# A change to a kernel

A Trainium2 kernel in raw Bass. Each change is traced through the code before it is run; then its result is given, and at the end why.

## The inputs

From the reference program:

~~~python
D_MODEL = 2048
BATCH = 1
SEQ = 256
DEPTH = 2
CHUNK = 64
N_MIXERS = 2
POOL_WINDOWS = (2, 4, 8, 16)
N_POOL_GROUPS = len(POOL_WINDOWS)
POOL_GROUP_DIM = D_MODEL // N_POOL_GROUPS
HGRN_EXPAND = 128
HGRN_HEADS = D_MODEL // HGRN_EXPAND
HGRN_DK = HGRN_EXPAND
HGRN_DV = D_MODEL // HGRN_HEADS
D_FF = -(-8 * D_MODEL // (3 * 256)) * 256
N_MOD = 6
EPS = 1e-6
kernel_name = 'hybrid_pool_hgrn2_adaln_trunk'
_drawn_inputs = setup_inputs
def setup_inputs(seed: int = 0) -> dict:
    key = jax.random.key(seed)
    ks = jax.random.split(key, 16)
    n_pool = (DEPTH + 1) // 2
    n_hgrn = DEPTH // 2
    D, G = D_MODEL, POOL_GROUP_DIM
    nrm = jax.random.normal
    f32 = jnp.float32
    return {
        'x': nrm(ks[0], (BATCH, SEQ, D), f32),
        'c': nrm(ks[1], (BATCH, D), f32),
        'norm_mix_gain': 1.0 + 0.02 * nrm(ks[2], (DEPTH, D), f32),
        'norm_ffn_gain': 1.0 + 0.02 * nrm(ks[3], (DEPTH, D), f32),
        'w_ada': 0.5 * D ** -0.5 * nrm(ks[4], (DEPTH, D, N_MOD * D), f32),
        'b_ada': 0.02 * nrm(ks[5], (DEPTH, N_MOD * D), f32),
        'pool_w': G ** -0.5 * nrm(ks[6], (n_pool, N_POOL_GROUPS, G, G), f32),
        'pool_scale': 1.0 + 0.02 * nrm(ks[7], (n_pool, D), f32),
        'hgrn_w_in': D ** -0.5 * nrm(ks[8], (n_hgrn, D, 4 * D), f32),
        'hgrn_w_out': D ** -0.5 * nrm(ks[9], (n_hgrn, D, D), f32),
        'hgrn_norm_gain': 1.0 + 0.02 * nrm(ks[10], (n_hgrn, D), f32),
        'hgrn_lb': 1.0 + 0.1 * nrm(ks[11], (DEPTH, D), f32),
        'w_ffn_in': D ** -0.5 * nrm(ks[12], (DEPTH, D, 2 * D_FF), f32),
        'w_ffn_out': D_FF ** -0.5 * nrm(ks[13], (DEPTH, D_FF, D), f32),
        'final_gain': 1.0 + 0.02 * nrm(ks[14], (D,), f32),
    }
def setup_inputs(seed=0):
    import zlib
    import numpy as np
    out = dict(_drawn_inputs(seed))
    spreads = {}
    factors = {'norm_mix_gain': 5.737,
     'norm_ffn_gain': 6.68,
     'pool_scale': 8.0,
     'hgrn_norm_gain': 8.0,
     'hgrn_lb': 3.54,
     'final_gain': 2.781}
    for name, (base, spread) in spreads.items():
        noise = np.random.default_rng([zlib.crc32(name.encode()), seed]).standard_normal(out[name].shape)
        drawn = base * np.exp(spread * noise) if base else spread * noise
        out[name] = __import__('jax').numpy.asarray(drawn.astype(out[name].dtype))
    for name, factor in factors.items():
        out[name] = (out[name] * factor).astype(out[name].dtype)
    return out
~~~

## The kernel

This version passes the check below. Parts that the changes do not touch are left out, as marked.

~~~python
from contextlib import ExitStack
import numpy as np
import concourse.bass as bass
from concourse import mybir
F32 = mybir.dt.float32
F32R = mybir.dt.float32r
BF16 = mybir.dt.bfloat16
ALU = mybir.AluOpType
ACT = mybir.ActivationFunctionType
AXX = mybir.AxisListType.X
P = 128
CH = 512
EPS = 1e-6
WINDOWS = (2, 4, 8, 16)
# ... lines 15 to 20 left out
    def get(self, name):
        return self.n.get(name, 0)
    def tick(self, name, k=1):
        self.n[name] = self.get(name) + k
def due(step, n, first, last):
    return [k for k in range(n) if first + k * (last - first + 1) // n == step]
def build(nc, x, c, norm_mix_gain, norm_ffn_gain, w_ada, b_ada, pool_w, pool_scale, hgrn_w_in,
          hgrn_w_out, hgrn_norm_gain, hgrn_lb, w_ffn_in, w_ffn_out, final_gain, out):
    D = x.shape[2]
    TB = x.shape[1] // P
    S = TB * P
    KD = D // P
    NCH = D // CH
    F = w_ffn_out.shape[1]
    KF = F // P
    NF = F // CH
    HG = CH // P
    HALF = KD // 2
    NL = 3 + len(LEVELS)
    UW = 2 * CH
# ... lines 41 to 48 stand in the diff
    TURN = 5
    HID = TURN + 8
    UPD = 16
    SUM = 3
    LA, LD = 7, 5
    TURN_F, TURN_Q, SELF = 24, 34, 37
    LEVEL = [[40 + 5 * j for j in range(NL - 2)]] * (NCH - 1) + [[40, 43, 46, 52, 55, 61, 64, 70]]
    TURN_OUT = [49, 58, 67]
    OUTPUT = [79] * (NCH - 1) + [74]
    SPAN_G = 4 * KD
    WUPDATE = [34, 39, 55]
    WFIRST = (NCH - 1) * HG
    C_A = NCH
    C_B = C_A + 2 * NA
# ... lines 63 to 71 left out
    A0, B0, H0, W0, IN1, OUT1 = (START[n] for n in (C_A, C_B, C_H, C_WOUT, C_IN1, C_OUT1))
    OUT0 = START[C_OUT0]
    FEATURES_B = A0 + 118
    SH_M, SC_M, G_M, SH_F, SC_F, G_F = range(6)
    HEAD = [(0, SH_M, 0), (0, SC_M, 0), (0, SH_M, 1), (0, SC_M, 1), (0, G_M, 0), (0, G_M, 1), (0, SH_F, 0), (0, SC_F, 0)]
    BEHIND = [((0, SH_F, 1), A0 + 2, A0 + 50, None), ((0, SC_F, 1), A0 + 56, A0 + 106, A0 + 116),
              ((0, G_F, 0), A0 + 118, A0 + 172, None), ((1, SH_M, 0), A0 + 180, A0 + 234, None),
              ((1, SH_M, 1), A0 + 242, A0 + 296, None), ((1, SC_M, 0), A0 + 304, OUT0 + 6, None),
              ((1, SC_M, 1), OUT0 + 14, OUT0 + 68, None), ((0, G_F, 1), OUT0 + 76, OUT0 + 132, OUT0 + 144),
              ((1, SH_F, 0), H0 + 20, H0 + 62, None), ((1, SH_F, 1), H0 + 68, H0 + 110, None),
              ((1, SC_F, 0), H0 + 116, H0 + 158, None), ((1, SC_F, 1), H0 + 164, H0 + 204, None),
              ((1, G_M, 0), H0 + 210, H0 + 246, None), ((1, G_M, 1), H0 + 254, W0 + 32, W0 + 47),
              ((1, G_F, 0), OUT1 - 116, OUT1 - 60, None), ((1, G_F, 1), OUT1 + 46, OUT1 + 84, OUT1 + 110)]
    UNITS = HEAD + [b[0] for b in BEHIND]
# ... lines 86 to 93 stand in the diff
    with ctx:
        def sb(name, shape, dt=F32, where=ctx):
            return where.enter_context(nc.sbuf_tensor(name, shape, dt))
        def sem(name):
            return ctx.enter_context(nc.semaphore(name))
        ones = sb("ones", [P, P])
        cols = sb("cols", [P, P])
        cond = sb("cond", [P, KD])
        mod = sb("mod", [P, 2, 2 * KD])
        gain = sb("gain", [P, KD])
        zero = sb("zero", [P, KD])
        lower = sb("lower", [P, KD])
        upper = sb("upper", [P, KD])
        ssq = sb("ssq", [P, TB, NCH])
# ... lines 108 to 114 stand in the diff
        h_hi = sb("h_hi", [P, KD, S], F32R)
        h_lo = sb("h_lo", [P, KD, S], F32R)
        raw = sb("raw", [P, RAW, 2, CH])
        w_hi = sb("w_hi", [P, SPL, 2, CH], F32R)
        w_lo = sb("w_lo", [P, SPL, 2, CH], F32R)
        ada = sb("ada", [P, ADA, UW])
        acc = sb("acc", [P, UW])
        feat = sb("feat", [P, 2, 2, S])
        gate = sb("gate", [P, 2, CH])
        tok = sb("tok", [P, TB, CH])
        with ExitStack() as pooling:
            pscale = sb("pscale", [P, NCH, CH], where=pooling)
            cond_rows = sb("cond_rows", [P, PE_FOLDS, P], where=pooling)
            padded = sb("padded", [P, HG, PAD + S], where=pooling)
            win = [sb(f"win{i}", [P, HG, PAD + S], where=pooling) for i in range(2)]
            diff = sb("diff", [P, HG, S], where=pooling)
            edge = sb("edge", [P, HG, PAD], where=pooling)
# ... lines 132 to 137 stand in the diff
        with ExitStack() as hgrn:
            fT = sb("fT", [P, HG, S], where=hgrn)
            kT = sb("kT", [P, HG, S], where=hgrn)
            bT = sb("bT", [P, HG, S], where=hgrn)
            qT = sb("qT", [P, HG, S], where=hgrn)
            dec = sb("dec", [P, 2, HG, S], where=hgrn)
            kdec = sb("kdec", [P, 2, HG, S], where=hgrn)
            qdec = sb("qdec", [P, 2, HG, P], where=hgrn)
            sdiag = sb("sdiag", [P, HG, TB, P], where=hgrn)
            scross = sb("scross", [P, HG, P], where=hgrn)
            smask = sb("smask", [P, HG * TB, P // 2], where=hgrn)
            vt = sb("vt", [P, TB, CH], where=hgrn)
            sg = sb("sg", [P, TB, CH], where=hgrn)
            og = sb("og", [P, TB, D], where=hgrn)
            keep = sb("keep", [P, HG * S], BF16, where=hgrn)
            masks = sb("masks", [P, len(LEVELS), P // 2], where=hgrn)
# ... lines 154 to 157 left out
        def bank_use(half, i, what, j=0):
            order = ["f", "q", "s"] + [("l", k) for k in range(NL - 2) if k % 2 == half]
            if i == NCH - 1:
                order = ["f", "q", "s"]
                steps = [(at, ("l", k)) for k, at in enumerate(LEVEL[i]) if k % 2 == half]
                steps += [(at, ("t", k)) for k, at in enumerate(TURN_OUT)]
                order += [x for _, x in sorted(steps)]
            order += ["o", ("t", NCH - 1)]
            return USES_BEFORE[half] + i * (4 + (NL - 2) // 2) + order.index((what, j) if what in "lt" else what) + 1
        USES_BEFORE = (1 + 3 * NCH + NF, 3 * NCH + NF)
        sq = fT[:, :, :].rearrange("p a s -> p (a s)").rearrange("p (t n) -> p t n", t=TB)
        feat_acc = feat[:, :, :, :].rearrange("p a b s -> p (a b s)")
        fgain = ada[:, 0:2].rearrange("p a n -> p (a n)")
        prod = [ctx.enter_context(nc.psum_tensor(f"prod{i}", [P, TB, CH], F32)) for i in range(2)]
        small = [ctx.enter_context(nc.psum_tensor(f"small{i}", [P, CH], F32)) for i in range(2)]
# ... lines 173 to 183 stand in the diff
        stored = sem("stored")
        consts = sem("consts")
        hgrn_consts = sem("hgrn_consts")
        w_used = sem("w_used")
        unit_reduced = sem("unit_reduced")
        small_full = [sem(f"small_full{i}") for i in range(2)]
        hi_ready = sem("hi_ready")
        unit_taken = sem("unit_taken")
        cond_ready = sem("cond_ready")
        lb_exp = sem("lb_exp")
        squared = sem("squared")
        rstd_ready = sem("rstd_ready")
        table_ready = sem("table_ready")
# ... lines 197 to 203 left out
        unit_summed = sem("unit_summed")
# ... lines 205 to 218 left out
        fT_ready = sem("fT_ready")
        b_ready = sem("b_ready")
        arg_ready = sem("arg_ready")
        qk_ready = sem("qk_ready")
        s_masked = sem("s_masked")
        s_ready = sem("s_ready")
        ovar_step = sem("ovar_step")
        ovar_ready = sem("ovar_ready")
        og_ready = sem("og_ready")
        y_ready = sem("y_ready")
        prod_free = [sem(f"prod_free{i}") for i in range(2)]
        small_free = [sem(f"small_free{i}") for i in range(2)]
        def evacuated(eng, chunk):
# ... lines 232 to 237 stand in the diff
            return u - 1 if u < len(HEAD) else max(u, len(HEAD) - 1) if u > len(HEAD) else len(HEAD) - 1
        block = ctx.enter_context(nc.Block())
        @block.sync
        def _(sp):
            t = Tally()
            def load_w(src):
                n = t.get("raw")
                slot = n % RAW
                if n >= RAW:
                    sp.wait_ge(lo_ready, n - RAW + 1)
                sp.dma_start(raw[:, slot], src.rearrange("(a p) n -> p a n", p=P)).then_inc(raw_loaded[slot], 16)
                t.tick("raw")
            def load_ada():
                u, k = t.get("ada") // KD, t.get("ada") % KD
# ... lines 252 to 267 stand in the diff
                    load_ada()
            def load_chunk(src, at, first, n, loaded=0):
                for s in range(n):
                    if s % 2 == 0 and s >= loaded:
                        k = first + s
                        load_w(src[k * P:(k + 2) * P, at:at + CH])
                    for span in SPAN.values():
                        for _ in due(t.get("step"), KD, *span):
                            load_ada()
                    t.tick("step")
            at = 0
            for src in (c, norm_mix_gain, norm_ffn_gain, hgrn_norm_gain, hgrn_lb):
                n = src.shape[0] * KD
                sp.dma_start(rows[at:at + n, :], src.rearrange("l (k p) -> (l k) p", p=P)).then_inc(params_loaded, 16)
                at += n
            load_unit()
            for tb in range(TB):
                sp.dma_start(xs[:, tb], x[0, tb * P:(tb + 1) * P, :]).then_inc(x_loaded, 16)
# ... lines 286 to 293 left out
            sp.dma_start(pscale[:, :, :].rearrange("p a n -> p (a n)"),
# ... lines 295 to 314 left out
                load_chunk(hgrn_w_in[0], i * CH + 3 * D, 0, KD)
                if i + 1 < NCH:
                    load_chunk(hgrn_w_in[0], i * CH + (D + CH), 0, KD)
                    load_chunk(hgrn_w_in[0], i * CH + CH, 0, KD)
            for first, n in ((0, WFIRST), (WFIRST, HG)):
                for half in range(2):
                    load_chunk(hgrn_w_out[0], half * CH, first, n)
            for n in range(2, NCH):
                load_chunk(hgrn_w_out[0], n * CH, 0, KD)
            for j in range(NF):
                for o in range(2):
                    load_chunk(w_ffn_in[1], o * F + j * CH, 0, KD)
            for n in range(NCH):
# ... lines 328 to 334 stand in the diff
                sp.dma_start(out[0, tb * P:(tb + 1) * P, :], xs[:, tb]).then_inc(stored, 16)
            sp.wait_ge(stored, 16 * TB)
        N_CONSTS = 4 + PAD + 1
        N_HGRN_CONSTS = 4 + 2 * len(LEVELS)
        @block.gpsimd
        def _(pool):
            pool.memset(ident[:, :], 0.0).then_inc(consts, 1)
            pool.memset(ones[:, :], 1.0).then_inc(consts, 1)
            pool.memset(zero[:, :], 0.0).then_inc(consts, 1)
            pool.memset(padded[:, :, 0:PAD], 0.0).then_inc(consts, 1)
            for n in range(PAD):
                pool.memset(inv[:, n:n + 1], 1.0 / (n + 1)).then_inc(consts, 1)
            pool.wait_ge(consts, 4 + PAD)
# ... lines 348 to 365 left out
        def _(pe):
# ... lines 367 to 370 left out
            def filled(ins, n):
                ins.then_inc(small_full[n], 1)
                t.tick(f"small{n}")
            def segment(chunk, hi, lo, first, n, after=None, before=None, begin=True, end=True):
# ... lines 375 to 377 left out
                for s in range(n):
                    if before is not None:
                        before(s)
                    g, k = t.get("step"), first + s
                    slot = g // 2 % SPL
                    wh, wl = w_hi[:, slot, g % 2], w_lo[:, slot, g % 2]
                    if g % 2 == 0:
                        pe.wait_ge(lo_ready, g // 2 + 1)
                    for tb in range(TB):
# ... lines 387 to 390 left out
                        mm = pe.matmul(o, lo[:, k, ts], wh, start=False, stop=(end and s == n - 1))
                    if g % 2:
                        mm.then_inc(w_used, 1)
                    t.tick("step")
                    if after is not None:
                        after(s)
                    for u, (_, last) in SPAN.items():
                        if g == last + SUM:
                            reduce_unit(u)
            def product(hi, lo, first=0, after=None, before=None):
                chunk = t.get("chunk")
                segment(chunk, hi, lo, first, STEPS[chunk], after, before)
                t.tick("chunk")
            def h_product(after=None, before=None, first=0):
                product(h_hi, h_lo, first, after, before)
            def multiply_loads(u):
# ... lines 407 to 428 stand in the diff
                    bank(half)
                    for j in range(2):
                        for tb in range(TB):
                            o = (j * TB + tb) * P
                            mm = pe.transpose(small[half][:, o:o + P], block_of(tb, 2 * half + j), ident[:, :])
                    filled(mm, half)
            def turn_tok():
                turn(lambda tb, b: tok[:, tb, b * P:(b + 1) * P])
            def turn_normalised():
                t.tick("tok")
                pe.wait_ge(tok_ready, t.get("tok"))
                turn_tok()
            def turn_hidden(chunk_at):
                evacuated(pe, chunk_at)
                turn_tok()
            def features(k):
                if k == 0:
                    turn_normalised()
                if k % HG == 0 and k // HG + 1 < NCH:
                    turn_normalised()
                if k % 2 == 0:
                    t.tick("h")
                    pe.wait_ge(h_ready, t.get("h"))
# ... lines 452 to 464 stand in the diff
                t.tick("h", 2)
                pe.wait_ge(h_ready, t.get("h"))
                h_product(first=n * HG)
            multiply_loads(4)
            pool_product(0)
            pool_product(1)
            reduce_unit(4)
            multiply_loads(5)
            pool_product(2)
# ... lines 474 to 481 stand in the diff
                if s % 2 == 0:
                    t.tick("h")
                    pe.wait_ge(h_ready, t.get("h"))
            def second_features(_):
                if t.get("step") - 1 in (FEATURES_B + 2, FEATURES_B + 10):
                    turn_normalised()
            for c2 in range(2 * NA):
                h_product(second_features, None if c2 else first_half)
            def second_half(s):
                if s % 2 == 0:
                    t.tick("h")
                    pe.wait_ge(h_ready, t.get("h"))
            for j in range(NF):
# ... lines 495 to 516 left out
            def turn_heads(i, what, block_of, j=0):
                for half in range(2):
                    use = bank_use(half, i, what, j)
                    bank_of(half, use)
                    for b in range(2):
                        for tb in range(TB):
                            o = (b * TB + tb) * P
                            mm = pe.transpose(small[half][:, o:o + P], block_of(tb, 2 * half + b), ident[:, :])
                    mm.then_inc(small_full[half], 1)
            def self_scores(i, k):
# ... lines 527 to 530 left out
                for hd in (2 * k, 2 * k + 1):
                    for blk in range(TB):
                        o = ((hd % 2) * TB + blk) * P
                        ts = slice(blk * P, (blk + 1) * P)
                        mm = pe.matmul(small[k][:, o:o + P], kT[:, hd, ts], qT[:, hd, ts], start=True, stop=True)
                mm.then_inc(small_full[k], 1)
            def level_scores(i, j):
# ... lines 538 to 540 left out
                for hd in range(HG):
                    if j == 0:
                        mm = pe.matmul(small[b][:, hd * P:(hd + 1) * P], kdec[:, b, hd, 0:P], qdec[:, b, hd, :],
                                       start=True, stop=True)
                        continue
                    for blk in range(TB):
                        o = (hd * TB + blk) * H
                        mm = pe.matmul(small[b][:, o:o + H], kdec[:, b, hd, blk * P:(blk + 1) * P],
                                       qdec[:, b, hd, blk * H:(blk + 1) * H], start=True, stop=True)
                mm.then_inc(small_full[b], 1)
            def output(i):
                pe.wait_ge(s_ready, i + 1)
                evacuated(pe, C_H + 4 * i + 2)
                for tb in range(TB):
                    bank_of(tb, bank_use(tb, i, "o"))
                    for hd in range(HG):
# ... lines 557 to 559 left out
                        mm = pe.matmul(small[tb][:, hs], sdiag[:, hd, tb], vt[:, tb, hs], start=(tb == 0), stop=True)
                    mm.then_inc(small_full[tb], 1)
# ... lines 562 to 564 left out
            def recurrence(_):
# ... lines 566 to 585 left out
            for _ in range(4 * NCH - 1):
# ... lines 587 to 591 left out
            for first, n in ((0, WFIRST), (WFIRST, HG)):
                for half in range(2):
                    segment(C_WOUT + half, h_hi, h_lo, first, n, recurrence, None if half else output_features,
                            first == 0, first > 0)
# ... lines 596 to 608 left out
        def _(act):
            t = Tally()
            def hi():
                n = t.get("pair")
                r, slot = n % RAW, n % SPL
# ... lines 614 to 616 left out
                act.activation(w_hi[:, slot], raw[:, r], ACT.Copy).then_inc(hi_ready, 1)
                t.tick("pair")
            def ahead():
                for _ in range(AHEAD // 2):
                    hi()
            def chunk(before=None, done=0):
                for k in range(STEPS[t.get("chunk")]):
# ... lines 624 to 626 left out
                    if before is not None:
                        before(k)
# ... lines 629 to 632 left out
            def take_unit(u):
                layer, section, half = UNITS[u]
                act.wait_ge(unit_reduced, u + 1)
                if is_gate(u):
                    earlier = sum(is_gate(v) for v in range(u))
                    if earlier:
                        act.wait_ge(x_updated, 2 * earlier)
                    act.activation(gate[:, :, :], modp[:, :, :], ACT.Copy).then_inc(unit_taken, 1)
                    return
                at = (KD if section in (SC_M, SC_F) else 0) + half * UB
                act.activation(mod[:, 0 if section < SH_F else 1, at:at + UB], modp[:, 0, 0:UB], ACT.Copy).then_inc(unit_taken, 1)
# ... lines 644 to 654 left out
            def sqrt_table():
                if t.get("table"):
                    act.wait_ge(table_ready, t.get("table"))
                act.activation(spare[:, :], zero[:, 0:1], ACT.Sqrt).then_inc(table_ready, 1)
# ... lines 659 to 666 left out
            def modulate(gains, shifts, n, into=None):
                for half in range(2):
# ... lines 669 to 671 left out
                    for j in range(2):
                        k = n * HG + 2 * half + j
                        dst = feat[:, half, j] if into is None else into[:, 2 * half + j, PAD:]
                        ins = act.activation(dst, small[half][:, j * S:(j + 1) * S], ACT.Identity,
                                             bias=shifts[:, k:k + 1], scale=gains[:, k:k + 1])
                    ins.then_inc(small_free[half], 1)
# ... lines 678 to 689 left out
            act.activation(cond[:, :], cols[:, 0:KD], ACT.Silu).then_inc(cond_ready, 1)
# ... lines 691 to 693 left out
            act.wait_ge(cond_ready, 1)
            for k in range(PE_FOLDS):
                rows_k = act.activation(cond_rows[:, k], ones[:, :], ACT.Identity, bias=zero[:, 0:1], scale=cond[:, k:k + 1])
# ... lines 697 to 709 left out
            for _ in range(HG):
# ... lines 711 to 718 left out
            for _ in range(HG):
# ... lines 720 to 772 left out
            def ffn_out(layer):
# ... lines 774 to 780 left out
                if layer == 0:
# ... lines 782 to 798 left out
            def modulate_output(n):
                for half in range(2):
                    act.wait_ge(small_full[half], bank_use(half, NCH - 1, "t", n))
                    act.wait_ge(h_ready, t.get("h") - 1)
                    for j in range(2):
                        k = n * HG + 2 * half + j
                        ins = act.activation(feat[:, half, j], small[half][:, j * S:(j + 1) * S], ACT.Identity,
                                             bias=zero[:, k:k + 1], scale=cols[:, C_HGAIN + k:C_HGAIN + k + 1])
                    ins.then_inc(small_free[half], 1)
                    t.tick("h")
            def recurrence(_):
# ... lines 810 to 842 left out
            for _ in range(4 * NCH - 1):
# ... lines 844 to 870 left out
        def _(dve):
            t = Tally()
            def lo():
                n = t.get("pair")
                r, slot = n % RAW, n % SPL
                dve.wait_ge(hi_ready, n + 1)
                dve.tensor_tensor(w_lo[:, slot], raw[:, r], w_hi[:, slot], ALU.subtract).then_inc(lo_ready, 1)
                t.tick("pair")
            def ahead():
                for _ in range(AHEAD // 2):
                    lo()
            def chunk(after=None, done=0, before=None):
                for k in range(STEPS[t.get("chunk")]):
                    if before is not None:
                        before(k)
                    if k >= done and k % 2 == 0:
                        lo()
                    if after is not None:
                        after(k)
                    for span in SPAN.values():
                        for _ in due(t.get("step"), KD, *span):
                            fold()
# ... lines 893 to 921 stand in the diff
            def norm_root():
                dve.wait_ge(squared, t.get("sq"))
                dve.tensor_reduce(rstd[:, :], ssq[:, :, :], AXX, ALU.add).then_inc(var_step, 1)
                t.tick("var")
                dve.wait_ge(var_step, t.get("var"))
                dve.tensor_scalar(rstd[:, :], rstd[:, :], 1.0 / D, EPS, ALU.mult, ALU.add).then_inc(var_step, 1)
                t.tick("var")
                dve.wait_ge(var_step, t.get("var"))
                dve.reciprocal(rstd[:, :], rstd[:, :]).then_inc(var_ready, 1)
                t.tick("norm")
            def gains_of(gains, branch, first, n, unit):
                dve.wait_ge(unit_taken, unit + 1)
                dve.scalar_tensor_tensor(gain[:, first:first + n], mod[:, branch, KD + first:KD + first + n], 1.0,
                                         cols[:, gains + first:gains + first + n], ALU.add, ALU.mult).then_inc(gain_ready, 1)
            def norm_prepare(gains, branch, unit):
                gains_of(gains, branch, 0, KD, unit)
                norm_root()
            def normalise(n, turned=0):
# ... lines 940 to 945 left out
                for tb in range(TB):
                    ins = dve.tensor_scalar(tok[:, tb], xs[:, tb, n * CH:(n + 1) * CH], rstd[:, tb:tb + 1], None, ALU.mult)
                ins.then_inc(tok_ready, 1)
# ... lines 949 to 968 left out
            def update(chunk_at, at, gates, unit):
                par = chunk_at % 2
                multiplied(dve, chunk_at)
                dve.wait_ge(unit_taken, unit + 1)
# ... lines 973 to 976 left out
                dve.tensor_tensor(tok[:, :, :], prod[par][:, :, :], term, ALU.mult).then_inc(prod_free[par], 1)
                evacuated(dve, chunk_at)
                xc = xs[:, :, at * CH:(at + 1) * CH]
                dve.tensor_tensor(xc, xc, tok[:, :, :], ALU.add).then_inc(x_updated, 1)
# ... lines 981 to 993 left out
            dve.tensor_tensor(lbt[:, 0], lbt[:, 2], lbt[:, 3], ALU.add).then_inc(lb_ready, 1)
# ... lines 995 to 997 left out
            for l in range(2):
                dve.tensor_tensor(lbt[:, 2 + l], lbt[:, 2 + l], lbt[:, 1], ALU.mult).then_inc(lb_ready, 1)
            dve.wait_ge(lb_ready, 4)
            dve.tensor_tensor(lbt[:, 0], lbt[:, 2], lbt[:, 3], ALU.add).then_inc(lb_ready, 1)
# ... lines 1002 to 1004 left out
            dve.tensor_scalar(upper[:, :], lower[:, :], -1.0, 1.0, ALU.mult, ALU.add).then_inc(lb_ready, 1)
            dve.wait_ge(cond_ready, 1)
            t.tick("sq", NCH * TB)
            def pool_group(n, w, between):
                src, span, lo_end = padded, 1, 1
                def done(ins):
                    ins.then_inc(pool_step, 1)
                    t.tick("pool")
                    between()
                    dve.wait_ge(pool_step, t.get("pool"))
                t.tick("small0")
                t.tick("small1")
                dve.wait_ge(small_free[0], t.get("small0"))
                dve.wait_ge(small_free[1], t.get("small1"))
                while span < w:
                    dst = win[0] if src is not win[0] else win[1]
                    done(dve.tensor_tensor(dst[:, :, lo_end:], src[:, :, lo_end:],
                                           src[:, :, lo_end - span:PAD + S - span], ALU.add))
                    src, span = dst, 2 * span
                    lo_end += span
                h = padded[:, :, PAD:]
                done(dve.scalar_tensor_tensor(diff[:, :, :], src[:, :, PAD:], 1.0 / w, h, ALU.mult, ALU.subtract))
                done(dve.tensor_tensor(edge[:, :, 0:w], src[:, :, PAD:PAD + w],
                                       inv[:, 0:w].unsqueeze(1).to_broadcast([P, HG, w]), ALU.mult))
                done(dve.tensor_tensor(diff[:, :, 0:w], edge[:, :, 0:w], h[:, :, 0:w], ALU.subtract))
                split_h(diff[:, :, :], n * HG, HG).then_inc(h_ready, 2)
            def pool_update(n):
                dve.wait_ge(pscale_loaded, 16)
                dve.wait_ge(unit_taken, 5 + n // 2)
                dve.tensor_tensor(pscale[:, n], pscale[:, n], gate[:, n % 2], ALU.mult).then_inc(pscale_ready, 1)
                dve.wait_ge(pscale_ready, n + 1)
# ... lines 1036 to 1059 stand in the diff
                lo()
            pool_group(2, WINDOWS[2], nothing)
            pool_group(3, WINDOWS[3], fold)
            folds(KD - PE_FOLDS - 7)
            pool_update(0)
            pool_update(1)
# ... lines 1066 to 1085 stand in the diff
                if g == FEATURES_B:
                    gains_of(C_GFFN, 1, HALF, HALF, UNIT[(0, SC_F, 1)])
                    normalise(2)
                if g == FEATURES_B + 8:
                    normalise(3, 1)
                    split_feat(2)
                if g == FEATURES_B + 16:
                    split_feat(3)
            for c2 in range(2 * NA):
                def first_half(k):
                    if k == 0:
                        normalise(1, 1)
                        split_feat(0)
                        split_feat(1)
                chunk(in_a, 0 if c2 else AHEAD, None if c2 else first_half)
            def add_gate(j):
# ... lines 1102 to 1104 left out
                dve.tensor_tensor(tok[:, :, :], prod[0][:, :, :], part_gate[:, j], ALU.add).then_inc(prod_free[0], 1)
            def add_value(j):
                multiplied(dve, C_B + 2 * j + 1)
                pv = part_value[:, j]
                dve.tensor_tensor(pv, prod[1][:, :, :], pv, ALU.add).then_inc(prod_free[1], 1)
                dve.wait_ge(silu_ready, j + 1)
                evacuated(dve, C_B + 2 * j + 1)
                dve.tensor_tensor(tok[:, :, :], tok[:, :, :], pv, ALU.mult).then_inc(hidden_ready, 1)
            def take_value(base, j):
                multiplied(dve, base + 2 * j + 1)
                evacuated(dve, base + 2 * j)
                dve.tensor_tensor(tok[:, :, :], tok[:, :, :], prod[1][:, :, :], ALU.mult).then_inc(prod_free[1], 1)
# ... lines 1117 to 1137 left out
            def ffn_out(layer):
                base = C_OUT1 if layer else C_OUT0
                for n in range(NCH):
                    def in_out(k):
                        if n == 0 and k == LD - 1:
                            take_value(C_IN1 if layer else C_B, NF - 1)
                        if n == 0 and k in (HID, HID + 1):
                            low_hidden(NF - 1, k - HID)
                        if n and k == UPD:
                            update(base + n - 1, n - 1, gate[:, (n - 1) % 2], UNIT[(layer, G_F, (n - 1) // 2)])
                    chunk(in_out)
                if layer == 0:
                    ahead()
                update(base + NCH - 1, NCH - 1, gate[:, 1], UNIT[(layer, G_F, 1)])
# ... lines 1152 to 1154 left out
            def forget(i):
                for half in range(2):
                    dve.wait_ge(small_free[half], bank_use(half, i, "f"))
                for hd in range(HG):
                    ins = dve.tensor_scalar(fT[:, hd], fT[:, hd], upper[:, i * HG + hd:i * HG + hd + 1],
                                            lower[:, i * HG + hd:i * HG + hd + 1], ALU.mult, ALU.add)
                ins.then_inc(fT_ready, 1)
                dve.wait_ge(fT_ready, i + 1)
                dve.tensor_scalar(kT[:, :, :], fT[:, :, :], -1.0, 1.0, ALU.mult, ALU.add)
                dve.tensor_scalar(dec[:, 0], fT[:, :, :], LN_FLOOR, None, ALU.max).then_inc(f_ready, 1)
            def cumulate(i):
                dve.wait_ge(log_ready, i + 1)
                dve.tensor_tensor_scan(bT[:, :, :].rearrange("p a s -> p (a s)"), keep[:, :],
                                       dec[:, 1].rearrange("p a s -> p (a s)"), 0.0, ALU.mult, ALU.add).then_inc(b_ready, 1)
# ... lines 1169 to 1181 left out
            def decayed(i, j):
# ... lines 1183 to 1187 left out
                if j == 0:
                    dve.tensor_tensor(kd[:, :, 0:P], kT[:, :, 0:P], d[:, :, 0:P], ALU.mult)
                    dve.tensor_tensor(qd, qT[:, :, P:], d[:, :, P:], ALU.mult).then_inc(qk_ready, 1)
                    return
                h = LEVELS[j - 1]
                dve.tensor_tensor(b4(kd, h)[:, :, 0], b4(kT[:, :, :], h)[:, :, 0], b4(d, h)[:, :, 0], ALU.mult)
                dve.tensor_tensor(qd.rearrange("p a s -> p (a s)").rearrange("p (n h) -> p n h", h=h),
                                  b4(qT[:, :, :], h)[:, :, 1], b4(d, h)[:, :, 1], ALU.mult).then_inc(qk_ready, 1)
            def self_scores(i, k):
                dve.wait_ge(small_full[k], bank_use(k, i, "s"))
                dve.tensor_tensor(sdiag[:, 2 * k:2 * k + 2].rearrange("p a b s -> p (a b) s"),
                                  small[k][:, :].rearrange("p (n s) -> p n s", s=P),
                                  ident[:, :].unsqueeze(1).to_broadcast([P, 2 * TB, P]), ALU.mult).then_inc(small_free[k], 1)
            def level_scores(i, j):
# ... lines 1202 to 1211 left out
                dve.tensor_tensor(smask[:, :, :], small[bk][:, :].rearrange("p (n s) -> p n s", s=P // 2), m,
                                  ALU.mult).then_inc(small_free[bk], 1)
# ... lines 1214 to 1218 left out
                dve.tensor_tensor(target, target, smask[:, :, :].rearrange("p n s -> p (n s)").rearrange("p (n h) -> p n h", h=h),
                                  ALU.add).then_inc(s_ready if j == NL - 3 else s_masked, 1)
            def output_norm(i):
                dve.wait_ge(osq_ready, TB * (i + 1))
                dve.tensor_reduce(hn[:, :, :].rearrange("p a b -> p (a b)"),
                                  sq.rearrange("p a (b s) -> p (a b) s", s=P), AXX, ALU.add).then_inc(ovar_step, 1)
                dve.wait_ge(ovar_step, 2 * i + 1)
                dve.tensor_scalar(hn[:, :, :], hn[:, :, :], 1.0 / P, EPS, ALU.mult, ALU.add).then_inc(ovar_step, 1)
                dve.wait_ge(ovar_step, 2 * i + 2)
                dve.reciprocal(hn[:, :, :], hn[:, :, :]).then_inc(ovar_ready, 1)
            def output_gate(i):
                dve.wait_ge(orstd_ready, i + 1)
                for tb in range(TB):
                    o = og[:, tb, i * CH:(i + 1) * CH].rearrange("p (b s) -> p b s", s=P)
                    dve.tensor_tensor(o, small[tb][:, :].rearrange("p (b s) -> p b s", s=P),
                                      hn[:, tb].unsqueeze(2).to_broadcast([P, HG, P]), ALU.mult).then_inc(small_free[tb], 1)
# ... lines 1235 to 1238 left out
                dve.tensor_tensor(o, o, sg[:, :, :], ALU.mult).then_inc(og_ready, 1)
# ... lines 1240 to 1244 left out
            def recurrence(_):
# ... lines 1246 to 1273 left out
            for _ in range(4 * NCH - 1):
                chunk(recurrence)
            def in_wout(k):
                recurrence(k)
                for n, at in enumerate(WUPDATE):
                    if t.get("step") == W0 + at:
                        update(C_WOUT + n, n, gate[:, n % 2], UNIT[(1, G_M, n // 2)])
# ... lines 1281 to 1285 left out
            update(C_WOUT + NCH - 1, NCH - 1, gate[:, 1], UNIT[(1, G_M, 1)])
# ... lines 1287 to 1299 left out
            for tb in range(TB):
                dve.scalar_tensor_tensor(xs[:, tb], xs[:, tb], rstd[:, tb:tb + 1], fgain, ALU.mult, ALU.mult).then_inc(y_ready, 1)
_NAMES = ["x", "c", "norm_mix_gain", "norm_ffn_gain", "w_ada", "b_ada", "pool_w", "pool_scale", "hgrn_w_in",
# ... lines 1303 to 1316 left out
~~~

## The check

Each version is built for the chip and then run in the instruction-level simulator with its race detector on. The run must end, and the outputs must be finite and agree with the reference within bounds. A version can fail by a data race, a semaphore race, a deadlock, NaN or inf, wrong values, a read of memory that it has not written, or a refusal by the build. The simulator fills memory that was never written with NaN and refuses most reads of bytes that still belong to an earlier tile.

## Change 1, to the kernel above

~~~diff
--- before.py
+++ after.py
@@ -41,8 +41,8 @@
     UB = UW // P
     RAW = 4
     SPL = 4
-    ADA = 4
-    PE_FOLDS = 8
+    ADA, ADA_HEAD = 4, 16
+    PE_FOLDS, PE_COLUMNS = 8, 4
     AHEAD = 4
     NA = 9
     EVAC = 7
@@ -86,8 +86,13 @@
     SPAN = {len(HEAD) + n: b[1:3] for n, b in enumerate(BEHIND)}
     TAKE = {len(HEAD) + n: b[3] or b[2] + SUM + 8 for n, b in enumerate(BEHIND)}
     UNIT = {u: n for n, u in enumerate(UNITS)}
-    def first_fold(u):
-        return PE_FOLDS if UNITS[u] in ((0, G_M, 0), (0, G_M, 1)) else 0
+    def folded(u):
+        if u >= len(HEAD):
+            return 0, KD
+        return (PE_FOLDS, KD) if is_gate(u) else (0, KD - PE_COLUMNS)
+    def ada_slot(n):
+        head = len(HEAD) * KD
+        return (n % ADA_HEAD, n // ADA_HEAD) if n < head else (n % ADA, head // ADA_HEAD + (n - head) // ADA)
     def is_gate(u):
         return UNITS[u][1] in (G_M, G_F)
     ctx = ExitStack()
@@ -108,7 +113,7 @@
         rstd = sb("rstd", [P, TB])
         hn = sb("hn", [P, TB, HG])
         spare = sb("spare", [P, 1])
-        bias = sb("bias", [33, CH])
+        bias = sb("bias", [97, CH])
         FILL = 192
         sb("fill", [P, FILL], mybir.dt.uint8)
         xs = sb("xs", [P, TB, D])
@@ -132,6 +137,7 @@
             inv = sb("inv", [P, PAD], where=pooling)
             lbt = sb("lbt", [P, 4, KD], where=pooling)
             rows = sb("rows", [P, P], where=pooling)
+            ada_head = sb("ada_head", [P, ADA_HEAD - ADA, UW], where=pooling)
         with ExitStack() as partial:
             part_gate = sb("part_gate", [P, NF, TB, CH], where=partial)
             part_value = sb("part_value", [P, NA, TB, CH], where=partial)
@@ -173,11 +179,11 @@
         modp = ctx.enter_context(nc.psum_tensor("modp", [P, 2, CH], F32))
         C_GMIX, C_GFFN, C_HGAIN, C_LB = KD, 3 * KD, 5 * KD, 6 * KD
         raw_loaded = [sem(f"raw_loaded{i}") for i in range(RAW)]
-        ada_loaded = [sem(f"ada_loaded{i}") for i in range(ADA)]
-        ada_free = [sem(f"ada_free{i}") for i in range(ADA)]
+        ada_loaded = [sem(f"ada_loaded{i}") for i in range(ADA_HEAD)]
+        ada_free = [sem(f"ada_free{i}") for i in range(ADA_HEAD)]
         params_loaded = sem("params_loaded")
         x_loaded = sem("x_loaded")
-        bias_loaded = sem("bias_loaded")
+        bias_loaded = [sem(f"bias_loaded{i}") for i in range(2)]
         pscale_loaded = sem("pscale_loaded")
         rows_ready = sem("rows_ready")
         fgain_loaded = sem("fgain_loaded")
@@ -232,6 +238,14 @@
             eng.wait_ge(prod_free[chunk % 2], chunk // 2 + 1)
         def multiplied(eng, chunk):
             eng.wait_ge(w_used, pairs_through(chunk))
+        def ada_buffer(slot):
+            return ada[:, slot] if slot < ADA else ada_head[:, slot - ADA]
+        def ada_arrived(eng, n):
+            slot, before = ada_slot(n)
+            eng.wait_ge(ada_loaded[slot], 16 * (before + 1))
+        def ada_used(eng, n):
+            slot, before = ada_slot(n)
+            eng.wait_ge(ada_free[slot], before + 1)
         def unit_buffer(u):
             return feat_acc if u < len(HEAD) and u % 2 else acc[:, :]
         def buffer_uses(u):
@@ -252,16 +266,16 @@
                 layer, section, half = UNITS[u]
                 at = section * D + half * UW
                 if k == ADA:
-                    if u:
-                        sp.wait_ge(unit_summed, 2 * u)
+                    if u > 1:
+                        sp.wait_ge(unit_summed, 2 * (u - 1))
                     for r in range(2):
-                        sp.dma_start(bias[32 * r:32 * r + 1, :],
-                                     b_ada[layer:layer + 1, at + r * CH:at + (r + 1) * CH]).then_inc(bias_loaded, 16)
-                n = t.get("ada")
-                slot = n % ADA
-                if n >= ADA:
-                    sp.wait_ge(ada_free[slot], n // ADA)
-                sp.dma_start(ada[:, slot], w_ada[layer, k * P:(k + 1) * P, at:at + UW]).then_inc(ada_loaded[slot], 16)
+                        row = 64 * (u % 2) + 32 * r
+                        sp.dma_start(bias[row:row + 1, :],
+                                     b_ada[layer:layer + 1, at + r * CH:at + (r + 1) * CH]).then_inc(bias_loaded[u % 2], 16)
+                slot, before = ada_slot(t.get("ada"))
+                if before:
+                    sp.wait_ge(ada_free[slot], before)
+                sp.dma_start(ada_buffer(slot), w_ada[layer, k * P:(k + 1) * P, at:at + UW]).then_inc(ada_loaded[slot], 16)
                 t.tick("ada")
             def load_unit(first=0, last=KD):
                 for _ in range(first, last):
@@ -328,7 +342,7 @@
                 load_chunk(w_ffn_out[1], n * CH, 0, KF)
             assert t.get("ada") == KD * len(UNITS)
             for slot in range(2):
-                sp.wait_ge(ada_free[slot], t.get("ada") // ADA)
+                ada_used(sp, t.get("ada") - ADA + slot)
             sp.dma_start(fgain, final_gain.rearrange("(a n) -> a n", a=1).to_broadcast([P, D])).then_inc(fgain_loaded, 16)
             for tb in range(TB):
                 sp.wait_ge(y_ready, tb + 1)
@@ -407,22 +421,43 @@
                 pe.wait_ge(unit_taken, u)
                 for k in range(PE_FOLDS):
                     n = u * KD + k
-                    slot = n % ADA
-                    pe.wait_ge(ada_loaded[slot], 16 * (n // ADA + 1))
+                    slot, _ = ada_slot(n)
+                    ada_arrived(pe, n)
                     for o in range(2):
-                        mm = pe.matmul(modp[:, o], cond_rows[:, k], ada[:, slot, o * CH:(o + 1) * CH], start=(k == 0), stop=False)
+                        mm = pe.matmul(modp[:, o], cond_rows[:, k], ada_buffer(slot)[:, o * CH:(o + 1) * CH], start=(k == 0), stop=False)
                     mm.then_inc(ada_free[slot], 1)
+            def multiply_columns(u, last):
+                for k in range(KD - PE_COLUMNS, KD):
+                    n = u * KD + k
+                    slot, _ = ada_slot(n)
+                    ada_arrived(pe, n)
+                    for j in range(UB):
+                        mm = pe.matmul(modp[:, 0, j:j + 1], ada_buffer(slot)[:, j * P:(j + 1) * P], cond[:, k:k + 1], start=False,
+                                       stop=(last and k == KD - 1 and j == UB - 1))
+                    mm.then_inc(ada_free[slot], 1)
+            def sum_columns(u, first, last):
+                pe.wait_ge(unit_summed, 2 * (u + 1))
+                a = unit_buffer(u)
+                for j in range(UB):
+                    mm = pe.matmul(modp[:, 0, j:j + 1], a[:, j * P:(j + 1) * P], ones[:, 0:1], start=first, stop=(first or (last and j == UB - 1)))
+                mm.then_inc(unit_reduced, 1)
+            def head_unit(u):
+                if u:
+                    pe.wait_ge(unit_taken, u)
+                pe.matmul(modp[:, 0, 0:UB], ones[:, :], zero[:, 0:UB], start=True, stop=False)
+                multiply_columns(u, False)
+                sum_columns(u, False, True)
             def reduce_unit(u):
-                a, begun = unit_buffer(u), first_fold(u) > 0
+                if not is_gate(u):
+                    pe.wait_ge(unit_taken, u)
+                    sum_columns(u, True, True)
+                    return
+                a, begun = unit_buffer(u), u < len(HEAD)
                 pe.wait_ge(unit_summed, 2 * (u + 1))
-                if u and not begun:
+                if not begun:
                     pe.wait_ge(unit_taken, u)
-                if is_gate(u):
-                    for o in range(2):
-                        mm = pe.matmul(modp[:, o], ones[:, :], a[:, o * CH:(o + 1) * CH], start=not begun, stop=True)
-                else:
-                    for j in range(UB):
-                        mm = pe.matmul(modp[:, 0, j:j + 1], a[:, j * P:(j + 1) * P], ones[:, 0:1], start=True, stop=True)
+                for o in range(2):
+                    mm = pe.matmul(modp[:, o], ones[:, :], a[:, o * CH:(o + 1) * CH], start=not begun, stop=True)
                 mm.then_inc(unit_reduced, 1)
             def turn(block_of):
                 for half in range(2):
@@ -452,13 +487,14 @@
             pe.wait_ge(consts, N_CONSTS)
             pe.wait_ge(params_loaded, 16 * 5)
             filled(pe.transpose(small[0][:, 0:P], rows[:, :], ident[:, :]), 0)
-            reduce_unit(0)
+            pe.wait_ge(cond_ready, 1)
+            head_unit(0)
             turn_normalised()
-            reduce_unit(1)
+            head_unit(1)
             turn_normalised()
-            reduce_unit(2)
+            head_unit(2)
             turn_normalised()
-            reduce_unit(3)
+            head_unit(3)
             turn_normalised()
             pe.wait_ge(rows_ready, 1)
             def pool_product(n):
@@ -474,8 +510,8 @@
             pool_product(3)
             reduce_unit(5)
             turn_normalised()
-            reduce_unit(6)
-            reduce_unit(7)
+            head_unit(6)
+            head_unit(7)
             def first_half(s):
                 if s == 0:
                     turn_normalised()
@@ -893,29 +929,31 @@
                     t.tick("step")
                 t.tick("chunk")
             def fold():
-                n = t.get("ada")
-                u, k = n // KD, n % KD
-                first = first_fold(u)
-                if k < first:
-                    n, k = n + first - k, first
-                slot, a = n % ADA, unit_buffer(u)
+                u = t.get("unit")
+                first, last = folded(u)
+                k = first + t.get("folds")
+                n = u * KD + k
+                slot, _ = ada_slot(n)
+                a = unit_buffer(u)
+                if k == first and buffer_uses(u) > 0:
+                    dve.wait_ge(unit_reduced, buffer_uses(u))
+                ada_arrived(dve, n)
                 if k == first:
-                    if buffer_uses(u) > 0:
-                        dve.wait_ge(unit_reduced, buffer_uses(u))
-                dve.wait_ge(ada_loaded[slot], 16 * (n // ADA + 1))
-                if k == first:
-                    ins = dve.tensor_scalar(a, ada[:, slot], cond[:, k:k + 1], None, ALU.mult)
+                    ins = dve.tensor_scalar(a, ada_buffer(slot), cond[:, k:k + 1], None, ALU.mult)
                 else:
-                    dve.wait_ge(ada_free[(n - 1) % ADA], (n - 1) // ADA + 1)
-                    ins = dve.scalar_tensor_tensor(a, ada[:, slot], cond[:, k:k + 1], a, ALU.mult, ALU.add)
+                    ada_used(dve, n - 1)
+                    ins = dve.scalar_tensor_tensor(a, ada_buffer(slot), cond[:, k:k + 1], a, ALU.mult, ALU.add)
                 ins.then_inc(ada_free[slot], 1)
-                t.n["ada"] = n + 1
-                if k == KD - 1:
-                    dve.wait_ge(ada_free[slot], n // ADA + 1)
-                    dve.wait_ge(bias_loaded, 32 * (u + 1))
+                t.tick("folds")
+                if k == last - 1:
+                    ada_used(dve, n)
+                    dve.wait_ge(bias_loaded[u % 2], 32 * (u // 2 + 1))
                     for r in range(2):
-                        b = a[32 * r:32 * r + 1, r * CH:(r + 1) * CH]
-                        dve.tensor_tensor(b, b, bias[32 * r:32 * r + 1, :], ALU.add).then_inc(unit_summed, 1)
+                        row = 64 * (u % 2) + 32 * r
+                        b = a[row:row + 1, r * CH:(r + 1) * CH]
+                        dve.tensor_tensor(b, b, bias[row:row + 1, :], ALU.add).then_inc(unit_summed, 1)
+                    t.tick("unit")
+                    t.n["folds"] = 0
             def folds(n):
                 for _ in range(n):
                     fold()
@@ -1036,24 +1074,24 @@
                 update(n, n, pscale[:, n], 4 + n // 2)
             def nothing():
                 pass
-            folds(KD)
-            folds(8)
+            folds(KD - PE_COLUMNS)
+            folds(6)
             norm_root()
-            folds(4)
+            folds(3)
             normalise(0)
-            folds(4)
+            folds(3)
             dve.wait_ge(consts, N_CONSTS)
-            folds(4)
+            folds(3)
             gains_of(C_GMIX, 0, 0, HALF, 1)
             normalise(1, 1)
+            folds(1)
+            pool_group(0, WINDOWS[0], fold)
+            folds(4)
             folds(2)
-            pool_group(0, WINDOWS[0], fold)
-            folds(KD - 6 - 4)
-            folds(3)
             normalise(2, 1)
-            folds(2)
+            folds(1)
             pool_group(1, WINDOWS[1], fold)
-            folds(KD - 5 - 5)
+            folds(4)
             gains_of(C_GMIX, 0, HALF, HALF, 3)
             normalise(3, 1)
             for _ in range(HG):
@@ -1066,20 +1104,20 @@
             for _ in range(HG):
                 lo()
             folds(KD - PE_FOLDS)
-            folds(4)
+            folds(3)
             pool_update(2)
             folds(2)
             pool_update(3)
-            folds(4)
+            folds(2)
             norm_root()
             folds(2)
             normalise(0)
-            folds(4)
-            folds(12)
+            folds(3)
+            folds(9)
             t.tick("step", HG * NCH)
             t.tick("chunk", NCH)
             ahead()
-            folds(4)
+            folds(3)
             gains_of(C_GFFN, 1, 0, HALF, 7)
             def in_a(_):
                 g = t.get("step")
~~~

### Trace

1. Hunks in order.
 - Constants: `ADA_HEAD` = 16, `PE_COLUMNS` = 4.
 - `folded(u)` replaces `first_fold`, and `ada_slot(n)` gives (slot, earlier uses).
 - `bias` grows from 33 to 97 partitions. `ada_head` [P, 12, 1024] joins `pooling`.
 - `ada_loaded` and `ada_free` become 16 semaphores each, and `bias_loaded` becomes two.
 - Helpers `ada_buffer`, `ada_arrived`, `ada_used` are added.
 - SP `load_ada`: new bias rows and waits, new slots. The wait before `fgain` changes.
 - PE: `multiply_columns`, `sum_columns`, `head_unit` on `modp` bank 0, and `reduce_unit` is split.
 - DVE: `fold` counts `unit` and `folds`, and the head schedule has new counts.

2. Space. Does `ada_head` fit?
 - With PAD = 16 the `pooling` stack holds pscale 8192, cond_rows 4096, padded 4352, win 8704, diff 4096, edge 256, inv 64, lbt 256 and rows 512, which is 30528. Adding 12*4096 = 49152 gives 79680.
 - `partial` starts at the same base. F = 5632 and NF = 11, so it takes 11*4096 + 9*4096 = 81920.
 - `partial` already took 81920, so the new stack stays 2240 bytes under it.
 - `bias` costs 2048 bytes per partition whatever its row count.

3. Slots. For n < 128, KD = 16 makes the slot k and `before` u.
 - Unit 0 loads without a wait. Unit 1, k=12 waits for `ada_free[12]` >= 1. Unit 7, k=15 waits for 7.
 - n=128 gives slot 0, before 8; n=132 gives 9.
 - At the end n = 380 gives slot 0, before 8+63 = 71, so the wait is 72. The uses of slot 0 are 8+64 = 72. Slot 1 gives the same.
 - Each use yields one increment. Non-gate head units have k 0..11 on DVE and 12..15 on PE; gates have 0..7 on PE and 8..15 on DVE. Later units are all DVE.

4. Can two engines' increments of one `ada_free` meet the same wait? Slot 12 is PE in unit 3 and DVE in unit 4. The unit 4 load waits for 4, so unit 3 has already incremented, and the DVE fold waits for that load. The increments are serial. `ada_used(dve, n - 1)` is reached only by the preceding fold of the same unit.

5. DVE counts. The needed total is 6*12 + 2*8 = 88. `done` calls per group are 4, 5, 6, 7.
 - Units 0 to 3: 12+6+3+3+3 = 27, +1 = 28, +4 in group 0 = 32, +4+2 = 38, +1+5 = 44, +4 = 48. This is exactly four units.
 - Unit 4: group 3 gives 7, then `KD - PE_FOLDS - 7` = 1, total 8. Unit 5: 8.
 - Units 6 and 7: 3+2+2+2+3+9+3 = 24.
 - The later spans have 16 dues each, matching `(0, KD)`.
 - `gains_of(..., 1)` comes after fold 27, past unit 1's end at 24. The unit 3 gains follow fold 48, and unit 7's follow fold 88. None waits for a unit that DVE has yet to sum.

6. Could the SP and PE queues lock?
 - Unit 2, k=12 needs `head_unit(1)` columns, which follow the turn of tok 1, which needs `normalise(0)` after fold 21. Folds 13 to 21 use unit 1 loads. The k=12..15 loads of unit 1 need only `head_unit(0)`, and that waits for `cond_ready`.
 - Unit 3, k=12 needs the turn of tok 2, from `normalise(1, 1)` after fold 27, in unit 2, k 0..2. Unit 4, k=12 needs tok 3 after fold 38, in unit 3.
 - Unit 7, k=12 needs the turn before `head_unit(6)`, which is `normalise(0)` after 9 unit 6 folds.
 - Unit 6, k<8 needs `multiply_loads(5)`, which waits only for unit 4 to be taken.
 - In each case the load's dependence lies earlier than the fold that the old four-slot ring required. Lines 286 to 293 and 295 to 314 of SP are left out, but none of these waits is later than the one it replaces.

7. Bias rows. Odd units use rows 64 and 96, and 97 rows cover both.
 - Input `b` is `a[row:row+1, ...]` and the other is `bias[row:row+1, :]`, so both start in one quadrant; the Trainium skill's VectorE page makes that the safe case.
 - The reduction adds all partitions, so the row is free to move.
 - Reuse: unit 2 waits for `unit_summed` >= 2, when unit 0 has finished; unit 23 waits for 44, when unit 21 has finished. `bias_loaded[u % 2]` is met at 32*(u//2+1), every DMA of that parity so far. The next pair cannot start before the current pair has been added.

8. PSUM arithmetic in `head_unit`.
 - `ones` by `zero[:, 0:UB]` with start=True clears bank 0's bits, then writes zero to columns 0..7 and sets their bits. UB = 8, and `zero` has 16 columns.
 - `multiply_columns` has start=False, stationary `ada_buffer(slot)[:, j*P:(j+1)*P]` and moving `cond[:, k:k+1]`. The result is column j, feature j*128+m, summed over p for k=12..15.
 - `sum_columns(u, False, True)` adds the folded k 0..11 with the bias into the same columns. Had each column used start=True, later clears would have dropped the bits of columns still accumulating. Only one start occurs here.
 - Stop comes only at j=7. The PSUM page of the Trainium skill says last_mm has no observable effect on hardware. The read waits for `unit_reduced` on that last matmul.
 - Later units pass first=True: one matmul per column, no accumulation, as in the old loop.

9. Is `modp` still being read when PE begins the next unit? `head_unit(u)` waits for `unit_taken` >= u before the zero matmul, and `multiply_loads` does too. Unit 8 goes through `reduce_unit`, which waits before `sum_columns`. For gates past the head `begun` is false and the wait stays. No bank conflict appears.

10. First reads. `cond` on PE has the new `pe.wait_ge(cond_ready, 1)`. `ones` and `zero` have `pe.wait_ge(consts, N_CONSTS)`. ada slots 4..15 are written by DMA before each `ada_arrived`.

11. Accumulator reuse. Unit 2 waits for `unit_reduced` >= 1, unit 7 for 6 (unit 5), unit 8 for 7 (unit 6), unit 9 for 9. `feat_acc` for unit 7 is read by PE before `modulate` writes `feat`, which needs the gains of unit 7.

12. `ada_head` lies at bytes 30528 to 79680 of the shared region, over `part_gate` and `part_value`. Their products are issued by PE after `head_unit(7)`, which has waited for all of unit 7's folds and column loads. An evacuation that waits for those products is therefore ordered after every access to `ada_head`. The evacuation lines and any scratch target of the squares are left out. The GpSimd constants in `keep` and `masks` also lie under `part_value`, so they must already come late.

13. Weighing. Counts, slot totals, bias parity and bits all agree. The riskiest new access is the mixed accumulation in `modp[:, 0, 0:UB]`, closed by the single start=True zero matmul behind `pe.wait_ge(unit_taken, u)`. Next is the aliasing of `ada_head` with the partial sums, closed by PE order after `head_unit(7)`. What remains is the unseen lines and a possible strictness about stop flags. The forecast is a pass.

Verdict before the run: it passes the check (chance of passing: 83 in 100).

### Result

The version passed the check. It also gave the right result on a Trainium2 chip.

## Why change 1 passed

A near version failed with a semaphore race:

~~~text
SemaphoreRace: DVE (I-15761) waits for semaphore $138 bias_loaded >= 32, which can be met by SP (I-61) (incremented it to 16), SP (I-62) (incremented it to 32) and also by SP (I-85) (incremented it to 48), SP (I-86) (incremented it to 64): on hardware the wait may pass after either.
~~~

From that version to this one:

~~~diff
--- before.py
+++ after.py
@@ -184,5 +184,5 @@
         params_loaded = sem("params_loaded")
         x_loaded = sem("x_loaded")
-        bias_loaded = sem("bias_loaded")
+        bias_loaded = [sem(f"bias_loaded{i}") for i in range(2)]
         pscale_loaded = sem("pscale_loaded")
         rows_ready = sem("rows_ready")
@@ -272,5 +272,5 @@
                         row = 64 * (u % 2) + 32 * r
                         sp.dma_start(bias[row:row + 1, :],
-                                     b_ada[layer:layer + 1, at + r * CH:at + (r + 1) * CH]).then_inc(bias_loaded, 16)
+                                     b_ada[layer:layer + 1, at + r * CH:at + (r + 1) * CH]).then_inc(bias_loaded[u % 2], 16)
                 slot, before = ada_slot(t.get("ada"))
                 if before:
@@ -948,5 +948,5 @@
                 if k == last - 1:
                     ada_used(dve, n)
-                    dve.wait_ge(bias_loaded, 32 * (u + 1))
+                    dve.wait_ge(bias_loaded[u % 2], 32 * (u // 2 + 1))
                     for r in range(2):
                         row = 64 * (u % 2) + 32 * r
~~~

The easiest place to break is the bias prefetch. The old `sp.wait_ge(unit_summed, 2 * u)` held a unit's bias DMAs until the previous unit had been summed. The new wait, `2 * (u - 1)` for `u > 1`, lets two units' bias loads be in flight together, and unit 1 has no such wait at all.

The bytes stay apart because `row = 64 * (u % 2) + 32 * r` gives even units rows 0 and 32 and odd units rows 64 and 96. The count stays sound through `bias_loaded[u % 2]` and `32 * (u // 2 + 1)`. Before the next unit of one parity issues its loads, `unit_summed` shows that the earlier unit of that parity was added, so its wait had already passed.

The near version had these rows but one `bias_loaded`. Its message says that DVE's wait for 32 could be met by I-61 and I-62 and also by I-85 and I-86; these are likely the bias pairs of units 0 and 1. The rule comes from the message. The Trainium skill's DMA page agrees: two DMAs in flight on one semaphore can fill each other's count, so 32 need not mean that unit 0's rows have landed. The three differing lines split that count by parity.

The trace in hindsight. Step 7 decided it: it gave the row parity, the lagged `unit_summed` wait (2 for unit 2, 44 for unit 23) and the per-parity count of every DMA so far.

Step 6 is false in "which waits only for unit 4 to be taken": `multiply_loads(5)` also calls `ada_arrived` and stands on PE behind `pool_product(0)`, `pool_product(1)` and `reduce_unit(4)`. No cycle follows in the run.

Steps 2, 6 and 12 rested partly on left-out lines: the value of `PAD`, SP's order and the evacuations. The pass settles the fit, the queue order and the `ada_head` aliasing for the simulator, and also the open doubt about stop flags. The chip run was separate and gave the right result.

To carry over. When a change lets the next unit's DMAs start before the current unit's wait has passed, and that wait does not count their increments, check that the units in flight have separate buffer rows and also separate semaphores, unless the later unit's increments are ordered after those that the earlier wait counts, and that each semaphore's next use is held until its earlier wait has been passed or until the increments which that wait counts have been made.
